# A change to a kernel

A Trainium2 kernel in raw Bass. Each change is traced through the code before it is run; then its result is given, and at the end why.

## The inputs

From the reference program:

~~~python
D_MODEL = 1024
BATCH = 1
SEQ = 512
DEPTH = 2
N_HEADS = 16
N_KV_HEADS = 2
HEAD_DIM = 64
GROUP = N_HEADS // N_KV_HEADS
ROT_DIM = HEAD_DIM // 4
ROPE_THETA = 500000.0
WINDOW = 128
BLOCK = 128
CONV_CH = D_MODEL // 2
CONV_WIDTH = 31
D_FF = -(-(8 * D_MODEL) // (3 * 256)) * 256
EPS = 1e-6
Q_W = N_HEADS * HEAD_DIM
KV_W = N_KV_HEADS * HEAD_DIM
IN_W = Q_W + 2 * KV_W + 2 * CONV_CH + 2 * D_MODEL
SPLITS = tuple(int(s) for s in np.cumsum([Q_W, KV_W, KV_W, CONV_CH, CONV_CH, D_MODEL])[:])
DEPTH_2 = 1
EXPAND = 2
D_MIX = EXPAND * D_MODEL
D_SSD = D_MIX // 2
D_SB = D_MIX - D_SSD
N_SSD_HEADS = D_SSD // HEAD_DIM
N_SB_HEADS = D_SB // HEAD_DIM
SSD_GROUPS = 2
SSD_STATE = 128
CONV_WIDTH_2 = 4
D_CONV = D_SSD + 2 * SSD_GROUPS * SSD_STATE
SSD_CHUNK = 128
SB_BLOCK = 128
D_FF_2 = -(-8 * D_MODEL // (3 * 256)) * 256
N_MOD = 6
IN_SPLITS = [int(s) for s in np.cumsum([D_SSD, D_CONV, N_SSD_HEADS, D_SB, D_SB])]
D_IN_PROJ = IN_SPLITS[-1] + D_SB
def setup_inputs(seed=0):
    out = dict(first_inputs(seed))
    for name, value in second_inputs(seed + 1).items():
        if name != "x":
            out[name + "_2"] = value
    return out
def setup_inputs(seed=0):
    import zlib
    import numpy as np
    out = dict(_drawn_inputs(seed))
    spreads = {}
    factors = {'norm_mix': 4.391,
     'q_norm': 8.0,
     'k_norm': 8.0,
     'sinks': 8.0,
     'conv_b': 2.93,
     'conv_ln_g': 5.027,
     'conv_ln_b': 5.571,
     'norm_ffn': 2.827,
     'b_ada_2': 5.878,
     'norm1_w_2': 8.0,
     'conv_b_2': 64.0,
     'd_skip_2': 200.0,
     'ssd_norm_w_2': 173.07,
     'q_norm_w_2': 80.627,
     'k_norm_w_2': 86.918,
     'norm2_w_2': 22.727}
    for name, (base, spread) in spreads.items():
        noise = np.random.default_rng([zlib.crc32(name.encode()), seed]).standard_normal(out[name].shape)
        drawn = base * np.exp(spread * noise) if base else spread * noise
        out[name] = __import__('jax').numpy.asarray(drawn.astype(out[name].dtype))
    for name, factor in factors.items():
        out[name] = (out[name] * factor).astype(out[name].dtype)
    return out
~~~

## The kernel

This version passes the check below. Parts that the changes do not touch are left out, as marked.

~~~python
import concourse.bass as bass
from concourse import mybir
from contextlib import ExitStack
F32, F32R, BF16, I32 = mybir.dt.float32, mybir.dt.float32r, mybir.dt.bfloat16, mybir.dt.int32
ACT, ALU = mybir.ActivationFunctionType, mybir.AluOpType
AX = mybir.AxisListType
P, T, D = 128, 512, 1024
KT = D // P
BLK = T // P
DEPTH = 2
HD, NH = 64, 16
FT = 22
# ... lines 13 to 15 left out
RW, RR = 4, 2
C_U, C_K, C_Q, C_V, C_GATE, C_CO, C_WO, C_GU, C_DN = 0, 8, 9, 17, 18, 34, 38, 46, 90
C_LAYER = 112
B_DT, B_XBC, B_Z, B_V, B_Q, B_K, B_WO, B_GU, B_DN = 0, 1, 13, 21, 29, 37, 45, 61, 105
# ... lines 20 to 22 left out
    at, out = 0, {}
# ... lines 24 to 29 left out
XT = 12
# ... lines 31 to 36 left out
def build(nc, x_t, stream, ada, params, consts, masks, out_t):
    ctx = ExitStack()
    with ctx:
        def sb(name, shape, dt=F32, on=ctx):
            return on.enter_context(nc.sbuf_tensor(name, shape, dt))
        def stage(name):
            return ctx.enter_context(nc.semaphore(name))
# ... lines 44 to 47 left out
        with ExitStack() as region:
            soft_hi, soft_lo = sb("soft_hi", [P, 2, 1280], F32R, region), sb("soft_lo", [P, 2, 1280], F32R, region)
            weight = sb("weight", [P, 2, 1280], F32, region)
            later_sum, earlier_sum, all_sum = (sb(n, [P, P], F32R, region) for n in ("later_sum", "earlier_sum", "all_sum"))
        hh, hl = sb("hh", [P, KT, T], F32R), sb("hl", [P, KT, T], F32R)
        raw = sb("raw", [P, RR, D])
        wh, wl = sb("wh", [P, RW, D], F32R), sb("wl", [P, RW, D], F32R)
        tmp = sb("tmp", [P, 6, T])
# ... lines 56 to 58 left out
        rstd, root = sb("rstd", [P, T]), sb("root", [P, T])
# ... lines 60 to 63 left out
        eps, q_gain, neg_a, rstd_col = small[:, 0:1], small[:, 1:2], small[:, 2:3], small[:, 3:7]
# ... lines 65 to 88 left out
        with ExitStack() as region:
            xc = sb("xc", [P, XT, T], F32, region)
            xg = sb("xg", [P, BLK, D], F32, region)
            z = sb("z", [P, KT, T], F32, region)
            cb = sb("cb", [P, 2, T], F32, region)
            carried = sb("carried", [P, 3, D], F32, region)
            with ExitStack() as before_heads:
                bn = sb("bn", [P, 2, BLK, P], F32, before_heads)
                xd = sb("xd", [P, D], F32, before_heads)
                pre = sb("pre", [P, 2, T + 3], F32, before_heads)
                dt_t = sb("dt_t", [P, T], F32, before_heads)
                to_end, whole = sb("to_end", [P, BLK, NH], F32, before_heads), sb("whole", [P, BLK, NH], F32, before_heads)
# ... lines 101 to 106 stand in the diff
            sl_ = sb("ssd_l", [P, KT, T], F32R, region)
            q2, k2 = sb("q2", [P, KT, T], F32, region), sb("k2", [P, KT, T], F32, region)
            v2 = sb("v2", [P, BLK, D], F32, region)
            ls1 = sb("ls1", [P, 1280], F32, region)
        with ExitStack() as region:
            sb("under_oh", [P, 20, T], F32, region)
            oh, ol = sb("oh", [P, KT, T], F32R, region), sb("ol", [P, KT, T], F32R, region)
        bank = ctx.enter_context(nc.psum_tensor("bank", [P, 8, T], F32))
# ... lines 115 to 133 left out
        sq_ready, sq_used = stage("sq_ready"), stage("sq_used")
        root_ready, rstd_ready = stage("root_ready"), stage("rstd_ready")
        hh_ready, hl_ready = stage("hh_ready"), stage("hl_ready")
        x_new = stage("x_new")
        lin_free = stage("lin_free")
# ... lines 139 to 153 left out
        dt_log, neg_a_ready, dt_ready, dt_turned, dt_acs_ready = (stage(n) for n in ("dt_log", "neg_a_ready", "dt_ready", "dt_turned", "dt_acs_ready"))
# ... lines 155 to 157 left out
        run_ready, run_diff, run_exp, diff_exp = (stage(n) for n in ("run_ready", "run_diff", "run_exp", "diff_exp"))
        within_ready, across_ready, y_ready, y_out = (stage(n) for n in ("within_ready", "across_ready", "y_ready", "y_out"))
        y_normed, ssdh_ready, ssdl_ready = (stage(n) for n in ("y_normed", "ssdh_ready", "ssdl_ready"))
        blocks_ready, head_root, head_rstd, qk2_normed, v2_turned, v2_out = (stage(n) for n in ("blocks_ready", "head_root", "head_rstd", "qk2_normed", "v2_turned", "v2_out"))
# ... lines 162 to 167 stand in the diff
        square_sums = stage("square_sums")
        sum_ready = stage("sum_ready")
        down_ready = stage("down_ready")
# ... lines 171 to 186 left out
        ident, ones, swap, halves = cst_of("ident"), cst_of("ones"), cst_of("swap"), cst_of("halves")
        cos, sin = cst_of("cos"), cst_of("sin")
        minus_later, keep = cst_of("later"), cst_of("keep")
        minus_ones, head_blocks = keep, swap
        SQ_MIX, SQ_QK, SQ_LN, SQ_FFN, SQ_LAYER = 0, 8, 17, 21, 29
        M_U, M_K, M_KSPREAD, M_KSWAP, M_V, M_VT, M_GU, M_LAYER = 0, 8, 14, 17, 26, 28, 29, 73
# ... lines 193 to 196 left out
        ROOTS = 5
        KSUM, QSUM = 4, 16
        CB, MB, SB, RB = C_BLOCK2, DEPTH * M_LAYER, DEPTH * SQ_LAYER, ROOTS * DEPTH
        M_DT, M_XBC, M_Z, M_SQ, M_OUT = 0, 1, 13, 21, 37
        S_NORM1, S_SSD, S_HEADS, S_NORM2 = 0, 8, 16, 32
        N1, N2 = 2 * DEPTH, 2 * DEPTH + 1
        XN = 16 * DEPTH
        SSD_EARLY, SSD_STEP = 14, 6
# ... lines 205 to 214 left out
        PAIRS = NH // 2
        def piece(t, p, e):
            return 4 * t + 2 * p + e
        def ssd_blocks(t):
            return range(SSD_EARLY, 22) if t == 0 else range(SSD_STEP * t + 16, SSD_STEP * t + 22)
# ... lines 220 to 229 stand in the diff
        HEAD_FREE = {j: j - 3 if j < 14 else j - 1 for j in range(4, 16)} | {12: 9, 13: 10}
        SSD_BANK = {1: 7}
        MG2 = MB + M_OUT
        END_AT = 2 * BLK * NH
        acc_of = lambda i: bank[:, 4 + i % 3, :]
        half_cols = [slice(0, T // 2), slice(T // 2, T)]
        norm2_root = [bank[:, 5, half_cols[0]], bank[:, 6, half_cols[1]]]
        norm2_sum = [bank[:, 4, half_cols[0]], bank[:, 7, half_cols[1]]]
        norm1_squares = [xc[:, i, :] for i in range(KT)]
# ... lines 239 to 247 left out
        def _(sp):
# ... lines 249 to 253 left out
            for s in range(RR):
                sp.wait_ge(lo_ready, s + 1)
                sp.dma_start(raw[:, s, :], stream[RR + s]).then_inc(raw_in[s], 16)
# ... lines 257 to 259 left out
            with sp.Fori(1, passes) as i:
                for s in range(RR):
                    sp.wait_ge(lo_ready, i * RR + (s + 1))
                    sp.dma_start(raw[:, s, :], stream[bass.ds(i * RR + (s + RR), 1)].rearrange("a p n -> p (a n)")).then_inc(raw_in[s], 16)
            for c in range((passes + 1) * RR, N_CHUNKS):
                sp.wait_ge(lo_ready, c - RR + 1)
                sp.dma_start(raw[:, c % RR, :], stream[c]).then_inc(raw_in[c % RR], 16)
# ... lines 267 to 271 left out
        def _(pool):
            def rest(c, slot, raw_slot):
                pool.wait_ge(hi_ready, c + 1)
                nc.gpsimd.tensor_tensor(wl[:, slot, :], raw[:, raw_slot, :], wh[:, slot, :].bitcast(F32),
                                        ALU.subtract).then_inc(lo_ready, 1)
            def rests(first, end):
                passes = (end - first) // RW
                with pool.Fori(0, passes) as i:
                    for s in range(RW):
                        rest(i * RW + (first + s), (first + s) % RW, (first + s) % RR)
                for c in range(first + passes * RW, end):
                    rest(c, c % RW, c % RR)
# ... lines 284 to 294 left out
            done = 0
            for l in range(DEPTH):
                c0 = l * C_LAYER
                rests(done, c0 + C_U + 2 + RW)
                p = 0
                for i in range(C_U + 2, C_GATE + 16):
                    c = c0 + i
                    rest(c + RW, (c + RW) % RW, (c + RW) % RR)
# ... lines 303 to 305 left out
                        p += 1
                done = c0 + C_GATE + 16 + RW
            q0 = CB + B_Q
# ... lines 309 to 323 stand in the diff
            def join_third(t, e):
                pool.wait_ge(third_ready, 2 * t + e + 1)
                at = log1p[e][:, SB_AT[2] + P:SB_AT[2] + 2 * P]
# ... lines 327 to 352 left out
        def _(act):
            links = [0]
            def link(instruction):
                links[0] += 1
                instruction.then_inc(act_linked, 1)
                act.wait_ge(act_linked, links[0])
            af = nc.scalar.activation
            n_chunks = N_CHUNKS
            def round_chunk(c, wait_used=True):
                if isinstance(c, int) and c >= n_chunks:
                    return
                return round_slot(c, c % RW, c % RR, 16 * (c // RR + 1), wait_used)
# ... lines 365 to 369 left out
            def square(item, src):
                if item >= 2:
                    act.wait_ge(sq_used, item - 1)
                af(tmp[:, item % 2, :], src, ACT.Square).then_inc(sq_ready, 1)
            def root_of(item, dst, src, mean):
                act.wait_ge(sq_used, item)
                af(dst, src, ACT.Sqrt, bias=eps[0:src.shape[0], :], scale=mean).then_inc(root_ready, 1)
            def root_of_sum(n):
                act.wait_ge(sum_ready, n)
                af(root[:, :] if n <= N1 else bank[:, 5, :], bank[:, 4, :], ACT.Sqrt, bias=eps[:, :], scale=1.0 / D).then_inc(root_ready, 1)
            for j in range(4):
                act.dma_start(x[:, 2 * j:2 * j + 2, :], x_t[:, 2 * j:2 * j + 2, :]).then_inc(x_in[j], 16)
            def first_gained(t):
                act.wait_ge(x_in[t // 2], 16)
                af(hh[:, t, :], x[:, t, :], ACT.Copy, scale=par_l(0, "norm_mix", t)).then_inc(hh_ready, 1)
            def mix_square(t):
                af(q[:, t, :] if t else bank[:, 4, :], x[:, t, :], ACT.Square).then_inc(sq_ready, 1)
# ... lines 387 to 402 left out
            for l in range(DEPTH):
                c0, m0, s0 = l * C_LAYER, l * M_LAYER, l * SQ_LAYER
                if l:
                    for t in range(KT):
                        act.wait_ge(x_new, 16 * l - 8 + t + 1)
                        af(hh[:, t, :], x[:, t, :], ACT.Copy, scale=par_l(l, "norm_mix", t)).then_inc(hh_ready, 1)
# ... lines 409 to 414 left out
                def products(i):
                    for p in range(multiplied[0], multiplied[0] + PRODUCTS_AT[i]):
# ... lines 417 to 419 left out
                        if j == 0:
                            af(conv[:, t, :], glu[:, t, 0:T], ACT.Identity, bias=par_l(l, "conv_b", t), scale=w).then_inc(tap_ready, 1)
# ... lines 422 to 463 left out
                def exps(g):
# ... lines 465 to 470 left out
                    for i in range(4):
                        kv, at = i // 2, n * NH + 2 * (2 * j + i % 2) + i // 2
                        af(prob[:, g % 2, i, lo:], bank[:, b + kv, (i % 2) * 2 * P + lo:(i % 2 + 1) * 2 * P], ACT.Exp,
                           bias=neg_max[:, g % 2, i:i + 1], scale=q_scale[:, at:at + 1], accum_out=den[:, g % 2, i:i + 1])
# ... lines 475 to 537 left out
                for t in range(KT):
# ... lines 539 to 542 left out
                    af(hh[:, t, :], x[:, t, :], ACT.Copy, scale=par_l(l, "norm_ffn", t)).then_inc(hh_ready, 1)
# ... lines 544 to 570 left out
            def norm1_gain(t):
                af(norm1_gained[:, t, :], x[:, t, :], ACT.Copy, scale=mod_gain[:, 0, t:t + 1]).then_inc(gained, 1)
            def norm1_root_of(h):
                act.wait_ge(sum_ready, N1 + 1 + h)
                af(norm1_root[h], norm1_sum[h], ACT.Sqrt, bias=eps[:, :], scale=1.0 / D).then_inc(root_ready, 1)
            link(af(touched[:, :], eps[:, :], ACT.Sqrt))
            act.wait_ge(mod_ready, 2)
            for t in range(6):
                act.wait_ge(x_new, XN - 8 + t + 1)
                norm1_square(t, slice(0, T)).then_inc(sq_ready, 1)
# ... lines 581 to 584 left out
            norm1_square(7, half_cols[0]).then_inc(sq_ready, 1)
            norm1_root_of(0)
            for u in range(2 * KT):
# ... lines 588 to 590 left out
                if u == 0:
                    act.wait_ge(x_new, XN)
                    norm1_square(6, half_cols[1])
                    norm1_square(7, half_cols[1]).then_inc(sq_ready, 1)
# ... lines 595 to 600 left out
            af(neg_a[:, :], par_m("a_log"), ACT.Exp).then_inc(neg_a_ready, 1)
            def silu_xc(i):
                act.wait_ge(xc_conv, i + 1)
                af(xc[:, i, :], acc_of(i), ACT.Silu, bias=par_m("conv_b", i)).then_inc(xc_ready, 1)
            for i in range(XT + 1):
                act.wait_ge(used, CB + B_DT + i + 1)
                round_chunk(CB + B_DT + i + RW)
                if i == 3:
                    act.wait_ge(lin_free, MB + M_DT + 1)
                    link(af(acs_t[:, :], dt_t[:, :], ACT.Abs))
                    link(af(acs_t[:, :], acs_t[:, :], ACT.Exp, scale=-1.0))
                    af(acs_t[:, :], acs_t[:, :], ACT.Ln, bias=1.0).then_inc(dt_log, 1)
                if i == 11:
                    act.wait_ge(end_diff, 1)
                    af(whole[:, :, :].rearrange("p a b -> p (a b)"), bank[:, 7, END_AT:END_AT + BLK * NH], ACT.Exp)
                    af(to_end[:, :, :], to_end[:, :, :], ACT.Exp).then_inc(end_exp, 1)
                if i >= 3:
                    silu_xc(i - 3)
            silu_xc(XT - 2)
            silu_xc(XT - 1)
            def exp_within(t):
# ... lines 622 to 634 stand in the diff
                af(z[:, t, :], z[:, t, :], ACT.Silu).then_inc(z_ready, 1)
                if t == 0:
                    for g in range(2):
                        act.wait_ge(bn_turned, g + 1)
                        af(bn[:, g, :, :].rearrange("p a b -> p (a b)"), bank[:, 4 + g, :], ACT.Copy).then_inc(bn_out, 1)
            def copy_v(t):
                act.wait_ge(used, CB + B_V + t + 1)
                if t >= 2:
                    act.wait_ge(v2_turned, t - 1)
                af(v_tmp[t % 2][:, :], bank[:, 6, :], ACT.Copy).then_inc(v2_copied, 1)
                round_chunk(CB + B_V + t + RW)
            def put_v(t):
                act.wait_ge(v2_turned, t + 1)
                for b in range(BLK):
                    last = af(v2[:, b, t * P:t * P + P], bank[:, 7, b * P:b * P + P], ACT.Copy, scale=rstd_col[:, b:b + 1])
# ... lines 650 to 678 stand in the diff
                if t == 3:
                    head_square(0)
            def head_root_of(j):
                act.wait_ge(sq_used, SB + S_HEADS + j + 1)
                af(bank[:, HEAD_BANK[j], :], bank[:, HEAD_BANK[j], :], ACT.Sqrt, bias=eps[:, :], scale=1.0 / HD).then_inc(head_root, 1)
# ... lines 684 to 689 left out
            act.wait_ge(used, CB + B_WO + 1)
# ... lines 691 to 695 left out
            def log_of(t, p):
                for heads in [(0,), (1,)] if p else [(0, 1)]:
                    for e in heads:
                        act.wait_ge(abs_ready, piece(t, p, e) + 1)
                        af(log1p[e][:, part_at[p]], log1p[e][:, part_at[p]], ACT.Exp, scale=-1.0).then_inc(log_exp, 1)
                    for e in heads:
                        act.wait_ge(log_exp, piece(t, p, e) + 1)
                        af(log1p[e][:, part_at[p]], log1p[e][:, part_at[p]], ACT.Ln, bias=1.0).then_inc(log1p_ready, 1)
            def weights(t, p):
                for e in range(2):
                    act.wait_ge(cum_ready, piece(t, p, e) + 1)
                    af(weight[:, e, part_at[p]], logit[e][p], ACT.Exp).then_inc(weight_ready, 1)
            log_of(0, 0)
            for t in range(PAIRS):
# ... lines 710 to 718 left out
                for i in range(len(ssd_blocks(t))):
                    m = ssd_tile_after(t, i)
                    if m is not None:
                        act.wait_ge(used, CB + B_WO + m + 1)
# ... lines 723 to 726 left out
            def gain_of(t):
                af(x_gained[:, t, :], x[:, t, :], ACT.Copy, scale=mod_gain[:, 1, t:t + 1]).then_inc(gained, 1)
            def last_square(h):
                af(tmp[:, (SB + S_NORM2 + KT - 1) % 2, half_cols[h]], x[:, KT - 1, half_cols[h]], ACT.Square).then_inc(sq_ready, 1)
            def norm2_root_of(h):
                act.wait_ge(sum_ready, N2 + 2 + h)
                af(norm2_root[h], norm2_sum[h], ACT.Sqrt, bias=eps[:, :], scale=1.0 / D).then_inc(root_ready, 1)
# ... lines 734 to 738 left out
            act.wait_ge(sq_used, SB + S_NORM2 + KT - 2)
# ... lines 740 to 768 left out
        def _(dve):
# ... lines 770 to 772 left out
            def link(instruction):
                links[0] += 1
                instruction.then_inc(dve_linked, 1)
                dve.wait_ge(dve_linked, links[0])
            def invert(dst, src):
                roots[0] += 1
                dve.wait_ge(root_ready, roots[0])
                nc.vector.reciprocal(dst, src).then_inc(rstd_ready, 1)
                dve.wait_ge(rstd_ready, roots[0])
# ... lines 782 to 796 left out
            for l in range(DEPTH):
# ... lines 798 to 801 left out
                def mix_add(t):
                    item = l * SQ_LAYER + SQ_MIX
# ... lines 804 to 1100 left out
                def add_norm1_square(t):
                    dve.wait_ge(sq_ready, SB + S_NORM1 + t + 1)
# ... lines 1103 to 1131 left out
            def norm1_shifted(u):
                h, t = u // KT, u % KT
                dve.wait_ge(gained, t + 1)
                if t == 0:
                    dve.wait_ge(root_ready, RB + 1 + h)
# ... lines 1137 to 1139 left out
            def norm1_rest(u):
                h, t = u // KT, u % KT
                dve.wait_ge(hh_ready, 8 * N1 + u + 1)
                tt(hl[:, t, half_cols[h]], norm1_shift[u % 4], hh[:, t, half_cols[h]].bitcast(F32), ALU.subtract).then_inc(hl_ready, 1)
# ... lines 1144 to 1152 left out
            dve.wait_ge(used, CB + B_DT + 1)
# ... lines 1154 to 1156 left out
            for i in range(XT):
                s, acc = i % 2, acc_of(i)
                dve.wait_ge(used, CB + B_XBC + i + 1)
                tt(pre[:, s, 3:], bank[:, (MB + M_XBC + i) % 4, :], rstd[:, :], ALU.mult).then_inc(lin_free, 1)
                dve.wait_ge(lin_free, MB + M_XBC + i + 1)
                if i >= 3:
                    dve.wait_ge(xc_ready, i - 2)
                link(ts(acc, pre[:, s, 0:T], par_m("conv_w", 4 * i), None, ALU.mult))
                for j in range(1, 4):
                    last = stt(acc, pre[:, s, j:j + T], par_m("conv_w", 4 * i + j), acc, ALU.mult, ALU.add)
                    if j < 3:
                        link(last)
                last.then_inc(xc_conv, 1)
                if i == 2:
                    dve.wait_ge(dt_log, 1)
                    link(stt(dt_t[:, :], dt_t[:, :], 0.0, acs_t[:, :], ALU.max, ALU.add))
                    dve.wait_ge(neg_a_ready, 1)
                    link(ts(neg_a[:, :], neg_a[:, :], -1.0, None, ALU.mult))
# ... lines 1175 to 1181 stand in the diff
                if i == 8:
                    dve.wait_ge(end_ready, 1)
                    nc.vector.tensor_copy(rstd_col, bank[:, 7, RSTD_AT:RSTD_AT + BLK])
                    tt(to_end[:, :, :].rearrange("p a b -> p (a b)"), bank[:, 7, END_AT:END_AT + BLK * NH], acs_n.rearrange("p a b -> p (a b)"), ALU.subtract).then_inc(end_diff, 1)
            def scaled_z(t):
                dve.wait_ge(used, CB + B_Z + t + 1)
                tt(z[:, t, :], bank[:, (MB + M_Z + t) % 4, :], rstd[:, :], ALU.mult).then_inc(lin_free, 1)
            scaled_z(0)
            for g in range(2):
                dve.wait_ge(cb_ready, g + 1)
                tt(cb[:, g, :].rearrange("p (a b) -> p a b", a=BLK), bank[:, 6, :].rearrange("p (a b) -> p a b", a=BLK) if g == 0 else bank[:, 7, :].rearrange("p (a b) -> p a b", a=BLK),
                                 keep.unsqueeze(1).to_broadcast([P, BLK, P]), ALU.mult).then_inc(cb_out, 1)
            for u in range(8):
# ... lines 1195 to 1198 left out
                tt(xg[:, b, hf * T:hf * T + T].rearrange("p (a b) -> p a b", b=HD),
                                   bank[:, 4 + u % 4, :].rearrange("p (a b) -> p a b", b=HD),
                                   dt_n[:, b, 8 * hf:8 * hf + 8].unsqueeze(2).to_broadcast([P, 8, HD]), ALU.mult).then_inc(xg_ready, 1)
# ... lines 1202 to 1205 left out
            for b in range(3):
# ... lines 1207 to 1212 left out
                if b == 0:
                    nc.vector.tensor_copy(carried[:, 0, :], st).then_inc(state_out, 1)
                else:
                    dve.wait_ge(state_out, b)
                    link(tt(heads_of(carried[:, b, :]), heads_of(carried[:, b - 1, :]), per_head(whole[:, b, :]), ALU.mult))
                    tt(carried[:, b, :], carried[:, b, :], st, ALU.add).then_inc(state_out, 1)
            blocks_of = lambda ap: ap.rearrange("p (a b) -> p a b", a=BLK)
            def run_differences(t):
                dve.wait_ge(run_ready, t + 1)
                if t >= 2:
                    dve.wait_ge(y_ready, t - 1)
                for e in range(2):
                    h, dst = 2 * t + e, within[t % 2][e]
                    link(tt(blocks_of(dst), blocks_of(bank[:, e, :]), acs_n[:, :, h].unsqueeze(2).to_broadcast([P, BLK, P]), ALU.subtract))
                    ts(dst, dst, 0.0, None, ALU.min).then_inc(run_diff, 1)
            def finish_y(t):
                dve.wait_ge(y_ready, t + 1)
                dve.wait_ge(z_ready, t + 1)
                link(stt(xc[:, t, :], xc[:, t, :], par_m("d_skip", t), bank[:, 2 + t % 2, :], ALU.mult, ALU.add))
                tt(z[:, t, :], z[:, t, :], xc[:, t, :], ALU.mult).then_inc(y_out, 1)
# ... lines 1233 to 1237 left out
            dve.wait_ge(cb_out, 2)
            for t in range(KT):
                g = t // 4
# ... lines 1241 to 1249 stand in the diff
                    run_differences(t + 1)
                if t == 6:
                    invert(bank[:, 4, :], bank[:, 4, :])
# ... lines 1253 to 1255 left out
            def head_tile(i):
                if i < KT:
                    dve.wait_ge(ssdl_ready, i + 1)
                dve.wait_ge(used, CB + B_Q + i + 1)
                tt(q2[:, i, :] if i < 8 else k2[:, i - 8, :], bank[:, (MB + M_SQ + 1 + i) % 4, :], rstd[:, :], ALU.mult).then_inc(lin_free, 1)
            finish_y(KT - 1)
# ... lines 1262 to 1271 stand in the diff
                dst, gain = (q2[:, i, :], q_gain[:, :]) if i < 8 else (k2[:, i - 8, :], par_m("k_gain"))
                rstd_of = bank[:, HEAD_BANK[i], :]
                dve.wait_ge(head_root, i + 1)
# ... lines 1275 to 1282 left out
            def add_ssd(t):
                dve.wait_ge(used, CB + B_WO + t + 1)
# ... lines 1285 to 1289 left out
            nc.vector.tensor_copy(all_sum[:, :], minus_ones).then_inc(sums_ready, 1)
# ... lines 1291 to 1308 left out
            def heads_out(t):
                dve.wait_ge(oh_ready, t + 1)
                tt(ol[:, t, :], bank[:, 7, :], oh[:, t, :].bitcast(F32), ALU.subtract).then_inc(ol_ready, 1)
# ... lines 1312 to 1339 left out
            for t in range(KT - 1):
                dve.wait_ge(used, CB + B_WO + KT + t + 1)
# ... lines 1342 to 1346 left out
            def shifted(u):
                h, t = u // KT, u % KT
                dve.wait_ge(gained, KT + t + 1)
                if u == KT:
                    dve.wait_ge(root_ready, RB + 6)
# ... lines 1352 to 1354 left out
            def shifted_rest(u):
                h, t = u // KT, u % KT
                dve.wait_ge(hh_ready, 8 * N2 + 8 + u + 1)
                tt(hl[:, t, half_cols[h]], tmp[:, 2 + u % 4, half_cols[h]], hh[:, t, half_cols[h]].bitcast(F32), ALU.subtract).then_inc(hl_ready, 1)
            dve.wait_ge(half_ready, 1)
            last_x(0, (KT - 1) % 4).then_inc(x_half, 1)
            dve.wait_ge(root_ready, RB + 5)
# ... lines 1362 to 1365 left out
            dve.wait_ge(used, CB + B_WO + 2 * KT)
# ... lines 1367 to 1395 left out
        def _(pe):
            mm = nc.tensor.matmul
# ... lines 1398 to 1408 left out
            def sum_squares(item, dst, weights, start, stop):
                pe.wait_ge(sq_ready, item + 1)
                mm(dst, weights, tmp[:, item % 2, :], start=start, stop=stop).then_inc(sq_used, 1)
# ... lines 1412 to 1448 left out
            for l in range(DEPTH):
# ... lines 1450 to 1517 left out
                def scores(g):
# ... lines 1519 to 1532 left out
                    for i in range(2):
                        c = i * 2 * P
                        for kv in range(2):
                            half = slice(HD * kv, HD * kv + HD)
# ... lines 1537 to 1559 left out
                for g in range(16):
# ... lines 1561 to 1599 left out
                    for w in range(1 if n == 0 else 0, 2):
                        for kv in range(2):
                            half = slice(HD * kv, HD * kv + HD)
# ... lines 1603 to 1628 left out
                pe.wait_ge(root_ready, ROOTS * l + 5)
# ... lines 1630 to 1668 left out
            def norm1_sums(h):
                if h == 0:
                    pe.wait_ge(square_sums, 5)
                mm(norm1_sum[h], ones, norm1_squares[0][:, half_cols[h]], start=True, stop=False).then_inc(sq_used, 4)
                pe.wait_ge(sq_ready, SB + S_NORM1 + KT - 1 + h)
                mm(norm1_sum[h], ones, norm1_squares[6][:, half_cols[h]], start=False, stop=False)
                mm(norm1_sum[h], ones, norm1_squares[7][:, half_cols[h]], start=False, stop=True).then_inc(sum_ready, 1)
# ... lines 1676 to 1683 left out
            for u in range(2 * KT):
# ... lines 1685 to 1688 left out
                for i in range(2):
                    if u == 0:
                        pe.wait_ge(lo_ready, CB + i + 1)
# ... lines 1692 to 1695 left out
            for i in range(2, XT + 1):
                if i == 7:
                    pe.wait_ge(dt_ready, 1)
# ... lines 1699 to 1710 left out
            def turn_xs(u):
# ... lines 1712 to 1714 left out
                for i in range(4):
                    last = turn(bank[:, 4 + u % 4, i * P:i * P + P], xc[:, 4 * hf + i, b * P:b * P + P], ident)
                last.then_inc(xs_turned, 1)
            def states(b):
                pe.wait_ge(xd_ready, b + 1)
                if b >= 2:
                    pe.wait_ge(state_out, b - 1)
                if b == 0:
                    pe.wait_ge(xg_ready, 8)
# ... lines 1724 to 1739 stand in the diff
                    pe.wait_ge(xc_ready, XT)
                    for g in range(2):
                        for b in range(BLK):
                            last = turn(bank[:, 4 + g, b * P:b * P + P], xc[:, 8 + g, b * P:b * P + P], ident)
                        last.then_inc(bn_turned, 1)
                    pe.wait_ge(end_exp, 1)
                    for g in range(2):
                        for b in range(BLK):
                            at = slice(b * P, b * P + P)
                            last = mm(bank[:, 6 + g, at], xc[:, 8 + g, at], xc[:, 10 + g, at], start=True, stop=True)
# ... lines 1750 to 1755 left out
                if t == 3:
                    for u in range(4, 8):
                        turn_xs(u)
# ... lines 1759 to 1766 stand in the diff
                    pe.wait_ge(v2_out, t)
                for b in range(BLK):
                    last = turn(bank[:, 7, b * P:b * P + P], v_tmp[t % 2][:, b * P:b * P + P], ident)
                last.then_inc(v2_turned, 1)
            def half_v(h):
                t = h // 2
                c = CB + B_V + t
# ... lines 1774 to 1783 left out
            halves_of = [slice(0, HD), slice(HD, P)]
            for t in range(KT):
                half_v(2 * t)
                if t + 1 < KT:
# ... lines 1788 to 1793 stand in the diff
                    pe.wait_ge(lin_free, MB + M_SQ)
                if t >= 2:
                    pe.wait_ge(y_out, t - 1)
                pe.wait_ge(within_ready, 2 * t + 2)
                for b in range(BLK):
                    at = slice(b * P, b * P + P)
                    for e, half in enumerate(halves_of):
                        mm(bank[half, 2 + t % 2, at], xg[:, b, t * P + e * HD:t * P + e * HD + HD], within[t % 2][e][:, at],
                           start=b == 0, stop=b == 0, skip_group_check=True)
                pe.wait_ge(across_ready, 2 * t + 2)
                for b in range(1, BLK):
                    at = slice(b * P, b * P + P)
                    for e, half in enumerate(halves_of):
# ... lines 1807 to 1814 stand in the diff
                if i >= 4:
                    pe.wait_ge(qk2_normed, HEAD_FREE[i])
# ... lines 1817 to 1835 stand in the diff
                    pe.wait_ge(lin_free, MB + M_SQ + i - 3)
                c = CB + B_Q + i
                tile(c, c % RW, (MB + M_SQ + 1 + i) % 4, hh, hl, between(i))
            def ssd_block(n):
                t, kk = n // KT, n % KT
                c = CB + B_WO + t
# ... lines 1842 to 1844 left out
                        pe.wait_ge(ssd_added, t if t > 2 else 1)
                    else:
                        pe.wait_ge(ssdl_ready, KT)
                        pe.wait_ge(qk2_normed, 11 + t)
# ... lines 1849 to 1858 stand in the diff
                    pe.wait_ge(qk2_normed, 16)
                    pe.wait_ge(lin_free, MB + M_OUT)
                else:
                    pe.wait_ge(weight_ready, piece(t - 1, p, 1) + 1)
                for j in part_keys[p]:
                    n = T - j * P
                    for e, half in enumerate(halves_of):
                        at = SB_BANK[e][j]
                        mm(flat[:, at:at + n], k2[half, t, j * P:j * P + P], q2[half, t, j * P:T], start=j != 3, stop=False, skip_group_check=True)
# ... lines 1868 to 1872 left out
            def later_sums(t, p, e):
# ... lines 1874 to 1893 left out
                sums(soft_lo[:, e, :]).then_inc(cum_ready, 1)
# ... lines 1895 to 1942 left out
            def norm2_squares(h):
                if h == 0:
                    pe.wait_ge(sq_used, SB + S_NORM2 + KT - 1)
                mm(norm2_sum[h], ones, root[:, half_cols[h]], start=True, stop=False)
                pe.wait_ge(sq_ready, SB + S_NORM2 + KT + h)
                mm(norm2_sum[h], ones, tmp[:, (SB + S_NORM2 + KT - 1) % 2, half_cols[h]], start=False, stop=True).then_inc(sum_ready, 1)
# ... lines 1949 to 2001 left out
        at = np.cumsum([0, NH * HD, P, P, CT * P, CT * P, D, D])
# ... lines 2003 to 2014 left out
    at = np.cumsum([0, D, XT * P, NH, D, D, D])
# ... lines 2016 to 2075 left out
~~~

## The check

Each version is built for the chip and then run in the instruction-level simulator with its race detector on. The run must end, and the outputs must be finite and agree with the reference within bounds. A version can fail by a data race, a semaphore race, a deadlock, NaN or inf, wrong values, a read of memory that it has not written, or a refusal by the build. The simulator fills memory that was never written with NaN and refuses most reads of bytes that still belong to an earlier tile. The race detector takes semaphore waits and drains, with what follows from them, as order. Queue order serves between TensorE's matmuls and transposes, except in the row-tile case below; on another engine it does not order a compute instruction's write after an earlier compute instruction's read, whatever the distance. It also counts as data races, when nothing orders them, two engines on one PSUM bank and 32-partition quadrant, reads included; two matmuls from different row tiles of one tiling mode into one bank and quadrant; and two Pool instructions in which different Q7 cores both read or both write the same 16 partitions, the cores being counted from each operand's start partition. A wait on an engine's compute instruction covers its earlier compute instructions. Most reads of SBUF or PSUM bytes last written under another tensor's name are refused, padding included.

## Change 1, to the kernel above

~~~diff
--- before.py
+++ after.py
@@ -101,6 +101,10 @@
             sb("under_v2", [P, BLK, D], F32, region)
             acs_t = sb("acs_t", [P, T], F32, region)
             dt_acs = sb("dt_acs", [P, 2, BLK, NH], F32, region)
+            running_split, block_sum = sb("running_split", [P, T], F32R, region), sb("block_sum", [P, P], F32R, region)
+        with ExitStack() as region:
+            sb("under_squares", [P, KT, T], F32, region)
+            square_hi, square_lo = sb("square_hi", [P, 2, T], F32R, region), sb("square_lo", [P, 2, T], F32R, region)
         with ExitStack() as region:
             sh_ = sb("ssd_h", [P, KT, T], F32R, region)
             sp1 = sb("sp1", [P, 2048], F32, region)
@@ -162,6 +166,7 @@
         logit_ready, abs_ready, log_exp, log1p_ready, soft_ready, cum_ready, weight_ready, o_ready, oh_ready, ol_ready = (
             stage(n) for n in ("logit_ready", "abs_ready", "log_exp", "log1p_ready", "soft_ready", "cum_ready", "weight_ready", "o_ready", "oh_ready", "ol_ready"))
         tap_ready, tap_added = stage("tap_ready"), stage("tap_added")
+        y_summed, square_split = stage("y_summed"), stage("square_split")
         mean_out, var_out, gated = stage("mean_out"), stage("var_out"), stage("gated")
         co_ready, co_out = stage("co_ready"), stage("co_out")
         conv_summed, ln_summed = stage("conv_summed"), stage("ln_summed")
@@ -220,10 +225,12 @@
         def ssd_tile_after(t, i):
             n = ssd_blocks(t)[i] + 1
             return n // KT - 1 if n % KT == 0 else None
-        v_tmp = [root, ls1[:, 640:640 + T]]
+        v_tmp = [root, acs_t]
+        y_squares = [xc[:, 8, :], xc[:, 9, :]]
+        pick = block_sum[:, 0:NH]
         within = [[tmp[:, 2, :], tmp[:, 3, :]], [cos, sin]]
         across = [tmp[:, 4, :], tmp[:, 5, :]]
-        SQUARES_IN = {0: {}, 1: {}, 2: {5: 0}, 3: {2: 1, 5: 2}} | {i: {5: i - 1} for i in range(4, 16)}
+        SQUARES_IN = {0: {}, 1: {}, 2: {6: 0}, 3: {3: 1, 6: 2}} | {i: {6: i - 1} for i in range(4, 16)}
         ROOTS_AT = {0: [], 1: [], 2: [0], 3: [1, 2]} | {i: [i - 1] for i in range(4, 16)}
         NORMS_AT = {0: [], 1: [], 2: [0, 1]} | {i: [i - 1] for i in range(3, 16)}
         HEAD_BANK = [4 + j % 4 if j < 12 else 4 + j % 2 for j in range(16)]
@@ -309,15 +316,32 @@
             def ssd_rest(t):
                 pool.wait_ge(ssdh_ready, t + 1)
                 nc.gpsimd.tensor_tensor(sl_[:, t, :], z[:, t, :], sh_[:, t, :].bitcast(F32), ALU.subtract).then_inc(ssdl_ready, 1)
-            rests(done, q0 + RW)
-            ssd_rest(0)
-            ssd_rest(1)
-            for i in range(KT - 2):
+            def add_y_square(t):
+                item = SB + S_SSD + t
+                pool.wait_ge(sq_ready, item + 1)
+                if t % 4 > 1:
+                    pool.wait_ge(sq_used, item)
+                nc.gpsimd.tensor_tensor(y_squares[t // 4], y_squares[t // 4], tmp[:, item % 2, :], ALU.add).then_inc(sq_used, 2 if t % 4 == 1 else 1)
+            def square_rest(i):
+                item = SB + S_HEADS + i
+                pool.wait_ge(sq_ready, item + 1)
+                nc.gpsimd.tensor_tensor(square_lo[:, i % 2, :], tmp[:, item % 2, :], square_hi[:, i % 2, :].bitcast(F32), ALU.subtract).then_inc(square_split, 1)
+            rests(done, CB + B_V + RW)
+            for t in range(KT):
+                c = CB + B_V + t + RW
+                rest(c, c % RW, c % RR)
+                if t % 4:
+                    add_y_square(t)
+            for t in range(4):
+                ssd_rest(t)
+            for i in range(16):
+                square_rest(i)
                 c = q0 + RW + i
                 rest(c, c % RW, c % RR)
-                ssd_rest(i + 2)
+                if i + 4 < KT:
+                    ssd_rest(i + 4)
             pairs_from = CB + B_WO + 1 + RW
-            rests(q0 + RW + KT - 2, pairs_from)
+            rest(q0 + RW + 16, (q0 + RW + 16) % RW, (q0 + RW + 16) % RR)
             def soft_rest(t, p, e):
                 pool.wait_ge(soft_ready, piece(t, p, e) + 1)
                 nc.gpsimd.tensor_tensor(soft_lo[:, e, part_at[p]], soft[e][:, part_at[p]], soft_hi[:, e, part_at[p]].bitcast(F32), ALU.subtract).then_inc(soft_split, 1)
@@ -622,13 +646,22 @@
                 for e in range(2):
                     act.wait_ge(run_diff, 2 * t + e + 1)
                     af(within[t % 2][e], within[t % 2][e], ACT.Exp).then_inc(diff_exp, 1)
-            def exp_across():
+            def exp_across(t):
+                act.wait_ge(run_diff, 2 * t + 2)
                 for e in range(2):
-                    af(across[e], bank[:, e, :], ACT.Exp).then_inc(run_exp, 1)
+                    af(bank[:, e, :], bank[:, e, :], ACT.Exp).then_inc(run_exp, 1)
+            def y_square(t):
+                item = SB + S_SSD + t
+                act.wait_ge(y_out, t + 1)
+                act.wait_ge(sq_used, item - 1)
+                af(y_squares[t // 4] if t % 4 == 0 else tmp[:, item % 2, :], z[:, t, :], ACT.Square).then_inc(sq_ready, 1)
+            def y_root(g):
+                act.wait_ge(y_summed, g + 1)
+                af(bank[:, 4 + g, :], bank[:, 4 + g, :], ACT.Sqrt, bias=eps[:, :], scale=1.0 / (D // 2)).then_inc(root_ready, 1)
             for t in range(KT):
                 if t == KT - 1:
                     exp_within(0)
-                    exp_across()
+                    exp_across(0)
                 act.wait_ge(used, CB + B_Z + t + 1)
                 round_chunk(CB + B_Z + t + RW)
                 act.wait_ge(lin_free, MB + M_Z + t + 1)
@@ -650,29 +683,29 @@
                 last.then_inc(v2_out, 1)
             for t in range(1, KT):
                 exp_within(t)
+                exp_across(t)
                 if t != 6:
                     copy_v(t - 1)
-                act.wait_ge(y_ready, t)
-                exp_across()
                 if t == 6:
-                    root_of(SB + S_SSD + 4, bank[:, 4, :], bank[:, 4, :], 1.0 / (D // 2))
+                    y_root(0)
                 if t == 1:
                     act.wait_ge(state_out, 3)
                 put_v(t - 1)
-                act.wait_ge(y_out, t)
-                square(SB + S_SSD + t - 1, z[:, t - 1, :])
+                y_square(t - 1)
                 if t == 5:
                     copy_v(5)
             copy_v(KT - 1)
-            act.wait_ge(y_out, KT)
-            square(SB + S_SSD + KT - 1, z[:, KT - 1, :])
+            y_square(KT - 1)
             put_v(KT - 1)
-            root_of(SB + S_SSD + 8, bank[:, 5, :], bank[:, 5, :], 1.0 / (D // 2))
+            y_root(1)
             def head_square(i):
+                item, src = SB + S_HEADS + i, q2[:, i, :] if i < 8 else k2[:, i - 8, :]
+                act.wait_ge(lin_free, MB + M_SQ + i + 1)
+                act.wait_ge(sq_used, item - 1)
+                af(square_hi[:, i % 2, :], src, ACT.Square)
+                af(tmp[:, item % 2, :], src, ACT.Square).then_inc(sq_ready, 1)
                 act.wait_ge(used, CB + B_Q + i + 1)
                 round_chunk(CB + B_Q + i + RW)
-                act.wait_ge(lin_free, MB + M_SQ + i + 1)
-                square(SB + S_HEADS + i, q2[:, i, :] if i < 8 else k2[:, i - 8, :])
             for t in range(KT):
                 act.wait_ge(y_normed, t + 1)
                 af(sh_[:, t, :], z[:, t, :], ACT.Copy).then_inc(ssdh_ready, 1)
@@ -1175,7 +1208,10 @@
                     link(ts(tmp[:, 2, :], dt_t[:, :], neg_a[:, :], None, ALU.mult))
                     for b in range(BLK):
                         last = nc.vector.tensor_tensor_scan(acs_t[:, b * P:b * P + P], ones, tmp[:, 2, b * P:b * P + P], 0.0, ALU.mult, ALU.add)
-                    last.then_inc(dt_ready, 1)
+                    link(last)
+                    tt(pick, ident[:, 0:NH], ident[:, HD:HD + NH], ALU.add)
+                    link(nc.vector.tensor_copy(running_split[:, :], acs_t[:, :]))
+                    tt(running_split[HD:P, :], acs_t[HD:P, :], running_split[HD:P, :].bitcast(F32), ALU.subtract).then_inc(dt_ready, 1)
                 if i == 5:
                     dve.wait_ge(dt_turned, 1)
                     nc.vector.tensor_copy(dt_acs[:, :, :, :].rearrange("p a b c -> p (a b c)"), bank[:, 7, 0:2 * BLK * NH]).then_inc(dt_acs_ready, 1)
@@ -1241,9 +1277,11 @@
                 for e in range(2):
                     dve.wait_ge(diff_exp, 2 * t + e + 1)
                     tt(within[t % 2][e], within[t % 2][e], cb[:, g, :], ALU.mult).then_inc(within_ready, 1)
+                if t:
+                    dve.wait_ge(y_ready, t)
                 for e in range(2):
                     dve.wait_ge(run_exp, 2 * t + e + 1)
-                    tt(across[e], across[e], xc[:, 10 + g, :], ALU.mult).then_inc(across_ready, 1)
+                    tt(across[e], bank[:, e, :], xc[:, 10 + g, :], ALU.mult).then_inc(across_ready, 1)
                 if t:
                     finish_y(t - 1)
                 if t + 1 < KT:
@@ -1262,10 +1300,11 @@
             nc.vector.memset(minus_ones, -1.0)
             link(nc.vector.memset(head_blocks, 0.0))
             link(nc.vector.memset(head_blocks[0:HD, 0:HD], 1.0))
-            nc.vector.memset(head_blocks[HD:P, HD:P], 1.0).then_inc(blocks_ready, 1)
-            invert(bank[:, 5, :], bank[:, 5, :])
+            link(nc.vector.memset(head_blocks[HD:P, HD:P], 1.0))
+            nc.vector.tensor_copy(block_sum[:, :], head_blocks).then_inc(blocks_ready, 1)
             dve.wait_ge(lin_free, MB + M_SQ)
             head_tile(0)
+            invert(bank[:, 5, :], bank[:, 5, :])
             for t in range(4, KT):
                 normed_y(t)
             def norm_head(i):
@@ -1724,16 +1763,14 @@
                 for g in range(2):
                     last = mm(bank[:, 4 + 2 * (b % 2) + g, :], bn[:, g, b, :], xd[:, g * T:g * T + T], start=True, stop=True)
                 last.then_inc(state_ready, 1)
-            head_rows = [slice(0, NH), slice(HD, HD + NH)]
             def running(t):
                 if t == 0:
                     pe.wait_ge(lin_free, MB + M_SQ - 1)
                 else:
-                    pe.wait_ge(run_diff, 2 * t)
-                    pe.wait_ge(run_exp, 2 * t)
-                for e, rows in enumerate(head_rows):
-                    at = rows.start + 2 * t + e
-                    last = mm(bank[:, e, :], ident[rows, at:at + 1].to_broadcast([NH, P]), acs_t[rows, :], start=True, stop=True)
+                    pe.wait_ge(across_ready, 2 * t)
+                for e in range(2):
+                    h = 2 * t + e
+                    last = mm(bank[:, e, :], pick[:, h:h + 1].to_broadcast([P, P]), running_split[:, :], start=True, stop=True)
                 last.then_inc(run_ready, 1)
             for t in range(KT):
                 if t == 1:
@@ -1759,8 +1796,9 @@
                 if t in (4, 5, 6):
                     states(t - 4)
                 lin(CB + B_Z + t, MB + M_Z + t, (lambda kk: running(0) if kk == 2 else None) if t == KT - 1 else lambda kk: None)
-            def sum_y(t):
-                sum_squares(SB + S_SSD + t, bank[:, 4 + t // 4, :], ones, t % 4 == 0, t % 4 == 3)
+            def sum_y(g):
+                pe.wait_ge(sq_used, SB + S_SSD + 4 * g + 4)
+                mm(bank[:, 4 + g, :], ones, y_squares[g], start=True, stop=True).then_inc(y_summed, 1)
             def turn_v(t):
                 pe.wait_ge(v2_copied, t + 1)
                 if t:
@@ -1788,6 +1826,8 @@
                     running(t + 1)
                 if t:
                     turn_v(t - 1)
+                if t == 5:
+                    sum_y(0)
                 half_v(2 * t + 1)
                 if t == 0:
                     pe.wait_ge(state_out, 3)
@@ -1807,8 +1847,6 @@
                         last = mm(bank[half, 2 + t % 2, at], carried[:, b - 1, t * P + e * HD:t * P + e * HD + HD], across[e][:, at],
                                   start=False, stop=True, skip_group_check=True)
                 last.then_inc(y_ready, 1)
-                if t:
-                    sum_y(t - 1)
             def head_squares(i):
                 if i == 0:
                     pe.wait_ge(blocks_ready, 1)
@@ -1817,19 +1855,20 @@
                 else:
                     pe.wait_ge(y_normed, KT)
                     pe.wait_ge(v2_out, KT)
-                sum_squares(SB + S_HEADS + i, bank[:, HEAD_BANK[i], :], head_blocks, True, True)
+                pe.wait_ge(square_split, i + 1)
+                mm(bank[:, HEAD_BANK[i], :], block_sum[:, :], square_hi[:, i % 2, :], start=True, stop=False)
+                mm(bank[:, HEAD_BANK[i], :], block_sum[:, :], square_lo[:, i % 2, :], start=False, stop=True).then_inc(sq_used, 1)
             def between(i):
                 def put(kk):
-                    if i == 0 and kk == 6:
-                        sum_y(KT - 1)
+                    if i == 0 and kk == 7:
                         turn_v(KT - 1)
+                        sum_y(1)
                     if kk in SQUARES_IN[i]:
                         head_squares(SQUARES_IN[i][kk])
                 return put
             for i in range(16):
                 if i == 0:
-                    pe.wait_ge(run_diff, NH)
-                    pe.wait_ge(run_exp, NH)
+                    pe.wait_ge(across_ready, NH)
                 if i in (2, 3):
                     pe.wait_ge(y_out, KT - 3 + i)
                 if i >= 4:
@@ -1849,10 +1888,10 @@
                 last = three(bank[:, SSD_BANK.get(t, 6), :], c % RW, kk, sh_[:, kk, :], sl_[:, kk, :], kk == 0, kk == KT - 1)
                 if kk == KT - 1:
                     last.then_inc(used, 1)
-            for n in range(4):
+            for n in range(6):
                 ssd_block(n)
             head_squares(15)
-            for n in range(4, SSD_EARLY):
+            for n in range(6, SSD_EARLY):
                 ssd_block(n)
             def logits(t, p):
                 if t == 0:
~~~

### Trace

1. Hunks in order.
 - SBUF: `running_split` and `block_sum` join the first region. `square_hi` and `square_lo` sit above 16384 bytes of padding.
 - Semaphores `y_summed` and `square_split` are new.
 - `v_tmp[1]` becomes `acs_t`, `y_squares` is xc tiles 8 and 9, `pick` is 16 columns of `block_sum`, and `SQUARES_IN` moves 5 to 6 and 2 to 3.
 - Pool gains `add_y_square` and `square_rest`, and its chunk loop is recut.
 - ACT: exp of the run banks in place, `y_square`, `y_root`, a two-output `head_square`.
 - DVE: builds `pick` and `running_split`, multiplies across from PSUM, waits on `y_ready`, copies `block_sum`, moves one invert.
 - PE: `running` contracts 128 rows, `sum_y` is one matmul per group, head squares are two F32R matmuls, and `ssd_block` moves from 4 to 6.

2. Space. xc 24576, xg 16384, z 16384, cb 4096 and carried 12288 make 73728. `under_v2` ends at 90112, `acs_t` at 92160, `dt_acs` at 92672, `running_split` at 94720, `block_sum` at 95232. The second region ends with `ls1`: 16384+8192+16384+16384+16384+16384+5120 = 95232. The maximum of these two does not grow.

3. Aliases that follow. `square_hi` covers 16384 to 20480, which is xc tiles 8 and 9, hence `y_squares`. `square_lo` covers xc 10 and 11. All four lie in `sp1`. `running_split` and `block_sum` lie in `ls1`. Each needs an order, tested below.

4. `pick`: `ident[:, 0:NH]` plus `ident[:, HD:HD+NH]` gives 1 at rows h and 64+h. `running_split` holds the F32R high part in rows 0 to 63 and the remainder in rows 64 to 127, after `link` on the copy. The sum restores head h if row 64+h repeats head h. The removed `head_rows` took `slice(HD, HD + NH)` as sixteen head rows and picked row 64+2t+1 for head 2t+1, which agrees with a full copy; the packing lines are left out. Rows outside the heads meet weight 0, so they must be finite; `dt_t[:, :]` and `neg_a[:, :]` are computed over all rows, with their padding in omitted lines. `dt_ready` sits on the last of these DVE instructions, and PE waits on it at i == 7.

5. Run banks, t = 0, 3, 7. PE fills banks 0 and 1. DVE subtracts from both and raises `run_diff` to 2t+2. ACT waits `run_diff, 2 * t + 2` before rewriting the banks, so no DVE read overlaps. DVE waits `run_exp, 2 * t + e + 1` before reading bank e, and ACT may then be only on the other bank. PE's next `running(t+1)` waits `across_ready, 2 * (t+1)`, which is 2, 8 and, for the last one, 14. Tile 0 waits 16. The multiply has one PSUM input, which VectorE allows.

6. Does across lose its overwrite guard? ACT's removed `act.wait_ge(y_ready, t)` protected tmp 4 and 5 from PE's reads at t-1. DVE now has `dve.wait_ge(y_ready, t)` before writing. PE raises it at the end of iteration t-1, before the `running(t+1)` that waits on across(t), so there is no cycle.

7. Square counts, with B = SB + S_SSD. ACT writes y_squares[0] directly at t=0. Pool adds t=1 (+2), t=2 (+1), t=3 (+1), giving B+4; group 1 gives B+8. ACT's waits are B-1, B, B+1, B+2, B+3, B+4, B+5, B+6. For t=3 the reused tmp slot was read by add 1, which gives B+2. For t=7 it was read by add 5, which gives B+6. Pool's second and third adds wait `sq_used, item`, so each sees the preceding sum landed.

8. Can increments from PE and Pool meet one wait? Pool's first increment follows `sq_ready` from y_square(1), which ACT issued after `sq_used` B, all earlier PE increments included. PE's next increments are head squares, after `sum_y(1)` waited for B+8. The writers are separated.

9. Pool against ACT progress. Add 1 comes after rest of chunk B_V+1+RW; ACT rounds that in copy_v(1), iteration 2, before y_square(1). Add 3 needs copy_v(3), in iteration 4, then y_square(3) in the same iteration. PE's `sum_y(0)` at t = 5 needs only that. copy_v(5) comes after y_square(4) and needs half_v(11), which follows `sum_y(0)`. ACT's `y_root(0)` at t = 6 finds it issued.

10. End of the y phase: tile 0 at kk 7 runs turn_v(7), then `sum_y(1)`. copy_v(7) and y_square(7) precede put_v(7) on ACT, and y_square(7) needs only finish_y(7), ahead of DVE's memsets. DVE's moved invert follows head_tile(0), which waits `ssdl_ready, 1`. Pool gets there from `ssdh_ready`, after ACT's `y_root(1)`. None of these waits for the invert, because the first four `normed_y` use bank 4. The ring stays open.

11. Is `square_hi` written while `y_squares` is still read? ACT's y_root(0) and y_root(1) waited `y_summed` 1 and 2, covering the PE reads and the Pool adds before them; all head squares come later on ACT. For `square_lo`, xc 10 and 11 were last read by DVE's across; head_square waits `lin_free` from the later head_tile, and Pool waits on ACT's `sq_ready`. As to names, each is written as itself before its read. `sp1` and `ls1` serve the later pair phase; PE waits `qk2_normed, 16` before its logits.

12. Head squares: head_square(i) waits `sq_used` SB+S_HEADS+i-1, which is PE's head i-2, freeing slot i%2 of hi, and transitively Pool's read of tmp and PE's read of lo. For i=0 the count is B+7, Pool's add 6, which read the even tmp slot. `sq_ready` is on the second ACT write and covers the first. PE waits `square_split, i + 1`, then one group of two matmuls with start and stop right.

13. Pool's order in the head loop: square_rest(i), rest(q0+RW+i), ssd_rest(i+4). ACT writes sh_ 0 to 3 before head_square(0), so ssd_rest(0..3) finish. Tile 4+i needs rest i, hence head_square(i) and PE's head i-2, which lies in tile i-1 or earlier. head_tile(7) needs ssd_rest(7), reached at Pool i=3. Some ACT and DVE loop lines are left out. The chunk tail: 16 loop rests plus `rest(q0 + RW + 16)` end just before `pairs_from` = CB+B_WO+1+RW.

14. `block_sum` is rewritten after `link` on the memsets. DVE already waited for run_ready 8, so PE's reads of `pick` are over. `acs_t` as `v_tmp[1]` is first rewritten by copy_v(1), long after `dt_ready` and the transposes; `running` no longer reads it.

15. Bank 4 for `sum_y(0)`: state and transpose users ended before `state_out, 3`. head_squares(15) uses bank 5, while ssd_block 4 and 5 go to bank 6, so the later position disturbs nothing. Values: high plus remainder keeps the squares and running sums near fp32.

16. No fault emerges. The riskiest access is `square_hi` over `y_squares`, closed by `act.wait_ge(y_summed, g + 1)`. Next is the row-duplication premise of `pick`, supported by the old `head_rows`. The forecast is that the version passes.

Verdict before the run: it passes the check (chance of passing: 82 in 100).

### Result

The version passed the check. It also gave the right result on a Trainium2 chip.

## Why change 1 passed

A near version read memory that it had not written, or went out of bounds:

~~~text
RuntimeError: Attempt to read data for sbuf tensor hh (id: 16) accessed memory that's potentially conflicting with
  - soft_lo (line 41, 
~~~

From that version to this one (the hunks that bear on the fault; 6 others are left out):

~~~diff
--- before.py
+++ after.py
@@ -102,4 +102,8 @@
             acs_t = sb("acs_t", [P, T], F32, region)
             dt_acs = sb("dt_acs", [P, 2, BLK, NH], F32, region)
+            running_split, block_sum = sb("running_split", [P, T], F32R, region), sb("block_sum", [P, P], F32R, region)
+        with ExitStack() as region:
+            sb("under_squares", [P, KT, T], F32, region)
+            square_hi, square_lo = sb("square_hi", [P, 2, T], F32R, region), sb("square_lo", [P, 2, T], F32R, region)
         with ExitStack() as region:
             sh_ = sb("ssd_h", [P, KT, T], F32R, region)
@@ -222,11 +226,9 @@
             n = ssd_blocks(t)[i] + 1
             return n // KT - 1 if n % KT == 0 else None
-        v_tmp = [root, ls1[:, 640:640 + T]]
+        v_tmp = [root, acs_t]
+        y_squares = [xc[:, 8, :], xc[:, 9, :]]
+        pick = block_sum[:, 0:NH]
         within = [[tmp[:, 2, :], tmp[:, 3, :]], [cos, sin]]
-        across = [[tmp[:, 4, :], tmp[:, 5, :]], [weight[:, 1, 0:T], weight[:, 1, T:2 * T]]]
-        y_squares = [weight[:, 0, 0:T], weight[:, 0, T:2 * T]]
-        running_split, pick, block_sum = soft_lo[:, 0, 0:T], earlier_sum[:, 0:NH], all_sum
-        square_hi = [soft_hi[:, 0, i * T:i * T + T] for i in range(2)]
-        square_lo = [soft_lo[:, 1, i * T:i * T + T] for i in range(2)]
+        across = [tmp[:, 4, :], tmp[:, 5, :]]
         SQUARES_IN = {0: {}, 1: {}, 2: {6: 0}, 3: {3: 1, 6: 2}} | {i: {6: i - 1} for i in range(4, 16)}
         ROOTS_AT = {0: [], 1: [], 2: [0], 3: [1, 2]} | {i: [i - 1] for i in range(4, 16)}
@@ -1209,5 +1211,5 @@
                     link(last)
                     tt(pick, ident[:, 0:NH], ident[:, HD:HD + NH], ALU.add)
-                    link(nc.vector.tensor_copy(running_split, acs_t[:, :]))
+                    link(nc.vector.tensor_copy(running_split[:, :], acs_t[:, :]))
                     tt(running_split[HD:P, :], acs_t[HD:P, :], running_split[HD:P, :].bitcast(F32), ALU.subtract).then_inc(dt_ready, 1)
                 if i == 5:
~~~

The easiest break is where the new operands live. `running_split` is written at `i == 2` of the XT loop, and the later B_XBC, B_Z, B_V and B_Q tiles still read `hh`.

The near version placed it at `soft_lo[:, 0, 0:T]`. `soft_hi` takes 2*1280*4 = 10240 bytes. Its region closes just before `hh` is allocated, so `soft_lo` starts 10240 bytes into `hh`, exactly at tile 5. `square_lo` at `soft_lo[:, 1, ...]` starts at 15360, still inside the 16384 bytes of `hh`.

The message names `hh` and `soft_lo`. Its list is cut off, so `running_split` as the first writer is likely. The rule, from the check, refuses most reads of bytes last written under another tensor's name. The near values would also have overwritten live `hh`; their effect on a chip is not run.

Here `running_split, block_sum = sb("running_split", ...)` lie at 92672 to 95232, above the live `dt_acs`. `square_hi, square_lo` lie over xc 8 to 11, whose last uses are ordered: `act.wait_ge(y_summed, g + 1)` covers 8 and 9, and the `lin_free` wait before the head squares follows DVE's last read of 10 and 11.

The trace in hindsight. The forecast was right. Steps 2 and 3 decided it by placing each new buffer in bytes, and steps 11 and 14 by testing the order of the uses that share those bytes.

Step 10: "y_square(7) needs only finish_y(7)" is false; `act.wait_ge(sq_used, item - 1)` also asks for B+6, as step 7 lists.

Step 13: "PE's head i-2, which lies in tile i-1 or earlier" is false for i = 2 and 3. Head 0 lies in tile 2 and head 1 in tile 3, so the bound is tile i, and the order still holds.

Step 4 rested on left-out packing for the repeated head rows, and step 10 on the unprinted body of `normed_y`; the pass settles the first for the values and the second for the hang.

To carry over. When scratch operands are placed in a tensor of a region that closed before another tensor was allocated, compute the byte overlap with that later tensor and check that the last read of what it then holds comes before the first scratch write, and that it is written as itself before any later read.
